# A change to a kernel

A Trainium2 kernel in raw Bass. Each change is traced through the code before it is run; then its result is given, and at the end why.

## The inputs

From the reference program:

~~~python
D_MODEL = 1024
BATCH = 1
SEQ = 512
DEPTH = 2
DEC_BATCH = 8
DEC_SEQ = 8
PAST_LEN = 4096
PAGE_SIZE = 128
D_MIX = D_MODEL
D_HALF = D_MIX // 2
LRU_HEADS = 8
LRU_HEAD_DIM = D_HALF // LRU_HEADS
LRU_CONV = 4
RG_C = 8.0
SC_CONV = 3
FFN_CONV = 3
D_FF = 2816
N_IN = 5 * D_HALF
EPS = 1e-6
kernel_name = "hybrid_rglru_shortconv_convffn_step"
_drawn_inputs = setup_inputs
def setup_inputs(seed: int = 0) -> dict:
    key = jax.random.key(seed)
    ks = iter(jax.random.split(key, 40))
    nrm = lambda shape, s: jax.random.normal(next(ks), shape, jnp.float32) * s
    d = {}
    d["x_prompt"] = nrm((BATCH, SEQ, D_MODEL), 1.0)
    d["x_sample"] = nrm((DEC_BATCH, DEC_SEQ, D_MODEL), 1.0)
    d["c_prompt"] = nrm((BATCH, D_MODEL), 1.0)
    d["c_sample"] = nrm((DEC_BATCH, D_MODEL), 1.0)
    d["state_lru_h"] = nrm((DEPTH, DEC_BATCH, D_HALF), 0.5)
    d["state_lru_conv"] = nrm((DEPTH, DEC_BATCH, LRU_CONV - 1, D_HALF), 0.5)
    d["state_sc_conv"] = nrm((DEPTH, DEC_BATCH, SC_CONV - 1, D_HALF), 0.5)
    d["state_ffn_conv"] = nrm((DEPTH, DEC_BATCH, FFN_CONV - 1, D_FF), 0.5)
    d["w_ada"] = nrm((DEPTH, D_MODEL, 6 * D_MODEL), 0.5 * D_MODEL ** -0.5)
    d["b_ada"] = nrm((DEPTH, 6 * D_MODEL), 0.01)
    d["norm1_g"] = 1.0 + nrm((DEPTH, D_MODEL), 0.01)
    d["norm2_g"] = 1.0 + nrm((DEPTH, D_MODEL), 0.01)
    d["w_in"] = nrm((DEPTH, D_MODEL, N_IN), D_MODEL ** -0.5)
    d["lru_conv_w"] = nrm((DEPTH, LRU_CONV, D_HALF), LRU_CONV ** -0.5)
    d["lru_conv_b"] = nrm((DEPTH, D_HALF), 0.01)
    d["lru_wa"] = nrm((DEPTH, LRU_HEADS, LRU_HEAD_DIM, LRU_HEAD_DIM), LRU_HEAD_DIM ** -0.5)
    d["lru_ba"] = nrm((DEPTH, D_HALF), 0.01)
    d["lru_wx"] = nrm((DEPTH, LRU_HEADS, LRU_HEAD_DIM, LRU_HEAD_DIM), LRU_HEAD_DIM ** -0.5)
    d["lru_bx"] = nrm((DEPTH, D_HALF), 0.01)
    u = jax.random.uniform(next(ks), (DEPTH, D_HALF), jnp.float32, 0.9, 0.999)
    a0 = u ** (1.0 / RG_C)
    d["lru_lambda"] = jnp.log(a0) - jnp.log1p(-a0)
    d["sc_conv_w"] = nrm((DEPTH, SC_CONV, D_HALF), SC_CONV ** -0.5)
    d["w_out"] = nrm((DEPTH, D_MIX, D_MODEL), D_MIX ** -0.5)
    d["ffn_w_up"] = nrm((DEPTH, D_MODEL, 2 * D_FF), D_MODEL ** -0.5)
    d["ffn_conv_w"] = nrm((DEPTH, FFN_CONV, D_FF), FFN_CONV ** -0.5)
    d["ffn_w_down"] = nrm((DEPTH, D_FF, D_MODEL), D_FF ** -0.5)
    d["final_g"] = 1.0 + nrm((D_MODEL,), 0.01)
    return d
def setup_inputs(seed=0):
    import zlib
    import numpy as np
    out = dict(_drawn_inputs(seed))
    spreads = {}
    factors = {'norm1_g': 3.772,
     'norm2_g': 26.719,
     'lru_ba': 43.319,
     'lru_bx': 30.467,
     'final_g': 31.062,
     'lru_conv_b': 4.554}
    for name, (base, spread) in spreads.items():
        noise = np.random.default_rng([zlib.crc32(name.encode()), seed]).standard_normal(out[name].shape)
        drawn = base * np.exp(spread * noise) if base else spread * noise
        out[name] = __import__('jax').numpy.asarray(drawn.astype(out[name].dtype))
    for name, factor in factors.items():
        out[name] = (out[name] * factor).astype(out[name].dtype)
    return out
~~~

## The kernel

This version passes the check below. Parts that the changes do not touch are left out, as marked.

~~~python
from contextlib import ExitStack
import concourse.bass as bass
from concourse import mybir
F32 = mybir.dt.float32
F32R = mybir.dt.float32r
ALU = mybir.AluOpType
ACT = mybir.ActivationFunctionType
P = 128
EPS = 1e-6
RG_C = 8.0
def hybrid_trunk_kernel(nc, a, o):
    L, D = a["w_ada"].shape[:2]
    SEQ = a["x_prompt"].shape[1]
    NB, TS = a["x_sample"].shape[:2]
    DH = a["lru_lambda"].shape[1]
    DFF = a["ffn_conv_w"].shape[2]
    HD = a["lru_wa"].shape[2]
    KX, KH, KF = D // P, DH // P, DFF // P
    HALF = (SEQ + NB * TS) // 2
    HP, HB = SEQ // 2, NB // 2
    HS = HALF - HP
    TOK = 2 * HALF
    PADS = 3
    SB0, SW = PADS + SEQ, PADS + TS
    PADW = SB0 + NB * SW
    NJ = 1 + NB
    GROUPS = [8, 8, KF - 16]
    NST_ = NB * TS
    assert (KX, KH, KF, HALF, NJ) == (8, 4, 22, 288, 9)
    V_BADA, V_N1, V_N2, V_CW, V_CB, V_BA, V_BX, V_LAM, V_SW = 0, 48, 56, 64, 80, 84, 88, 92, 96
    V_FW, V_SH, V_SLC, V_SSC, V_SF, V_SP, V_NSP, VN = 108, 174, 206, 302, 366, 718, 722, 726
    VT = [(0, 108, 4, 0), (1, 98, 4, 108), (2, 96, 4, 206), (3, 64, 4, 302),
          (4, 128, 5, 0), (5, 128, 5, 128), (6, 96, 5, 256)]
    N_LCS, N_SCS, N_HS, N_LCP, N_SCP, N_HP, N_FP, N_FS, NN = 0, 96, 160, 192, 204, 212, 216, 260, 612
    NST = [(0, 96), (96, 96), (192, 68), (260, 128), (388, 128), (516, 96)]
    NSO = [("lru_conv_s", 0, 0, 96, 0), ("sc_conv_s", 1, 0, 64, 0), ("lru_h_s", 1, 64, 32, 0),
# ... lines 37 to 39 left out
    T_CS, T_HS, T_BS, T_GL, T_WOUT = 4, 8, 12, 16, 20
    T_UP, T_DN = [28, 52, 76], [44, 68, 88]
    TL, PL = 96, 48
    MOD_SH1, MOD_G1, MOD_SH2, MOD_SC2, MOD_G2 = 0, 16, 24, 32, 40
    MOD_SC1 = 8
    with ExitStack() as ctx:
        def sb(name, shape, dt=F32):
            return ctx.enter_context(nc.sbuf_tensor(name, shape, dt))
        def sem(name):
            return ctx.enter_context(nc.semaphore(name))
        X = sb("X", [P, KX, 2, HALF])
        NH = sb("norm_hi", [P, KX, 2, HALF], F32R)
        NL = sb("norm_lo", [P, KX, 2, HALF], F32R)
        MH = sb("mid_hi", [P, 8, 2, HALF], F32R)
        ML = sb("mid_lo", [P, 8, 2, HALF], F32R)
        RAW = sb("w_raw", [P, 2, 8, 256])
        WH = sb("w_hi", [P, 2, 8, 256], F32R)
        WL = sb("w_lo", [P, 2, 8, 256], F32R)
        AW = sb("ada_w", [P, 2048])
        CT = sb("silu_c", [P, KX, 32])
        VEC = sb("vec", [P, L, VN])
        CUR = sb("vec_now", [P, VN])
        MOD = sb("mod", [P, 6 * KX, NJ])
        GS = sb("gain", [P, KX, NJ])
        BNEXT = sb("bias_next", [P, 16])
        ADS = sb("ada_rows", [P, 512])
        BLK = sb("gate_w", [P, 2, KH, P])
        IDN = sb("ident", [P, P])
        ONE = sb("ones", [P, P])
        AVG = sb("avg", [P, 1])
        EPST = sb("eps", [P, 1])
        STD = sb("std", [P, 6])
        RST = sb("rstd", [P, 6])
        FG = sb("final_gain", [P, KX])
        NS = sb("new_states", [P, NN])
        SMALL = sb("small", [P, 160])
        XTMP = sb("x_tmp", [P, 2, NST_])
        WORK = sb("work", [P, 15 * PADW])
        def wk(i):
            return WORK[:, i * PADW:(i + 1) * PADW]
        CIN = [wk(0), wk(1)]
        XC = [wk(2 + c) for c in range(KH)]
        Z = [wk(6 + c) for c in range(KH)]
        TR, TI, TT = wk(10), wk(11), wk(12)
        HID = [wk(13), wk(14)]
        UC, GE = [wk(2), wk(3)], [wk(4), wk(5)]
        ACC = wk(14)[:, 0:TOK]
        SQ = [wk(11)[:, 0:TOK], wk(12)[:, 0:TOK]]
        SQ0 = [NS[:, 0:TOK], CUR[:, 0:TOK]]
        RSS = wk(4)[:, 0:TOK]
        T1 = [wk(3)[:, 0:TOK], wk(5)[:, 0:TOK]]
        DIAG = WORK[:, 13 * PADW:13 * PADW + 6 * P].rearrange("p (i n) -> p i n", i=6)
        NSR = WORK[:, 7 * PADW:7 * PADW + 6 * P].rearrange("p (i n) -> p i n", i=6)
        XROW = WORK[:, 0:6 * D].rearrange("p (a n) -> p a n", a=6)
        VROW = WORK[:, 6 * D:6 * D + 15 * P].rearrange("p (a n) -> p a n", a=15)
        RAWF = [RAW[:, i].rearrange("p k n -> p (k n)") for i in range(2)]
        EARLY = [(AW[:], None), (RAWF[0], None), (RAWF[1], None), (WORK[:, 0:2048], None), (WORK[:, 2048:4096], None),
                 (WORK[:, 4096:6144], None), (AW[:], 0), (WORK[:, 0:2048], 3)]
        YROW = [RAW[:, i // 2].rearrange("p k n -> p (k n)")[:, (i % 2) * D:(i % 2 + 1) * D] for i in range(4)] \
            + [AW[:, 0:D], AW[:, D:2 * D]]
        PS = ctx.enter_context(nc.psum_tensor("ps", [P, 8, 512], F32))
        B_R, B_I, B_MISC, B_ADA = 4, 5, 6, 7
        def halves(t):
            return t[:, 0:TOK].rearrange("p (h n) -> p h n", h=2)
        def pr(t3):
            return t3[:, :, 0:HP]
        def sm(t3):
            return t3[:, :, HP:HALF].rearrange("p h (b t) -> p h b t", t=TS)
        def pp(t):
            return t[:, PADS:SB0].rearrange("p (h n) -> p h n", h=2)
        def spad(t):
            return t[:, SB0:PADW].rearrange("p (b n) -> p b n", b=NB)
        def sp4(t):
            return t[:, SB0:PADW].rearrange("p (h b n) -> p h b n", h=2, b=HB)[:, :, :, PADS:SW]
        def slot(s):
            return PS[:, 2 * s:2 * s + 2, 0:HALF]
        def perseq(v):
            return v.rearrange("p (h b u) -> p h b u", h=2, u=1).broadcast_to([P, 2, HB, TS])
        def token_tiles():
            return [(i, i // 2, (i % 2) * P, P) if i < 4 else (i, i - 4, HP, HS) for i in range(6)]
# ... lines 120 to 124 left out
        ada_rows_ready, ada_cols_done, mod_ready = sem("ada_rows_ready"), sem("ada_cols_done"), sem("mod_ready")
# ... lines 126 to 129 left out
        norm_f, norm_hi, norm_ready = sem("norm_f"), sem("norm_hi_ready"), sem("norm_ready")
        x_ready, sq_ready, acc_ready = sem("x_ready"), sem("sq_ready"), sem("acc_ready")
        stat_done, std_ready, diag_ready, rs_done = sem("stat_done"), sem("std_ready"), sem("diag_ready"), sem("rs_done")
        ns_ready, ns_rows, ns_out = sem("ns_ready"), sem("ns_rows"), sem("ns_out")
        dve_step, act_step, pool_step = sem("dve_step"), sem("act_step"), sem("pool_step")
        c_in, v_in, x_in, ident_ready = sem("c_in"), sem("v_in"), sem("x_in"), sem("ident_ready")
        c_cols, c_sig, c_ready, v_cols, v_ready = sem("c_cols"), sem("c_sig"), sem("c_ready"), sem("v_cols"), sem("v_ready")
        x_cols, lam_e = sem("x_cols"), sem("lam_e")
        y_gain, y_cols, y_out = sem("y_gain"), sem("y_cols"), sem("y_out")
        y_rows = [sem("y_rows_act"), sem("y_rows_dve")]
        early_full = [sem(f"early_full{k}") for k in range(KX)]
        t1_ready, rs_copied, ns_read = sem("t1_ready"), sem("rs_copied"), sem("ns_read")
        NVEC = 16 * L
        block = ctx.enter_context(nc.Block())
        def done(l, t):
            return l * TL + t + 5
        def read(l, t):
            return l * (TL // 2) + t // 2 + 2
        @block.sync
        def _(sp):
            for r, src in ((0, a["c_prompt"]), (8, a["c_sample"])):
                src = src.rearrange("b (k p) -> (b k) p", p=P)
                sp.dma_start(VROW[r:r + src.shape[0], 14, :], src).then_inc(c_in, 16)
            sp.dma_start(VROW[72:80, 14, :], a["final_g"].rearrange("(k p) -> k p", p=P)).then_inc(c_in, 16)
            sp.dma_start(XROW[:, 0:4, :], a["x_prompt"][0].rearrange("(a p) n -> p a n", p=P)).then_inc(x_in, 16)
            xs = a["x_sample"].rearrange("b t n -> (b t) n")
            for h in range(2):
                sp.dma_start(XROW[0:HS, 4 + h, :], xs[h * HS:(h + 1) * HS, :]).then_inc(x_in, 16)
            ada0 = a["w_ada"][0].rearrange("(k p) c -> k p c", p=P)
            for k, (dst, after) in enumerate(EARLY):
                if k == 3:
                    sp.wait_ge(x_cols, KX)
                if after is not None:
                    sp.wait_ge(ada_slices, after + 2)
                sp.dma_start(dst, ada0[k, :, 0:2048]).then_inc(early_full[k], 16)
            sp.wait_ge(ada_slices, 4)
            def load(p, s, src):
                src = src.rearrange("o (k p) c -> p (o k) c", p=P)
                sp.wait_ge(lo_done, p + 1)
                sp.dma_start(RAW[:, s, 0:src.shape[1], :], src).then_inc(raw_full[s], 16)
            with sp.Fori(0, L) as l:
                n = 0
                for c0 in (0, 3 * DH, 4 * DH, 2 * DH, DH):
                    for s in range(2):
                        load(l * PL + n, s, a["w_in"][bass.ds(l, 1), :, c0 + 256 * s:c0 + 256 * s + 256])
                        n += 1
                for j in range(4):
                    load(l * PL + n, j % 2, a["w_out"][bass.ds(l, 1), :, 256 * j:256 * j + 256])
                    n += 1
                for g, K in enumerate(GROUPS):
                    with sp.Fori(0, K // 2) as q:
                        for s in range(2):
                            load(l * PL + q * 2 + (n + s), s,
                                 a["ffn_w_up"][bass.ds(l, 1), :, bass.ds(q * 256 + (8 * g * P + s * DFF), 256)])
                    n += K
                    for j in range(4):
                        load(l * PL + n, j % 2,
                             a["ffn_w_down"][bass.ds(l, 1), 8 * g * P:(8 * g + K) * P, 256 * j:256 * j + 256])
                        n += 1
                assert n == PL
            ys = o["y_sample"].rearrange("b t n -> (b t) n")
            for i, h, t0, w in token_tiles():
                sp.wait_ge(y_rows[i % 2], i // 2 + 1)
                dst = o["y_prompt"][0, i * P:(i + 1) * P, :] if i < 4 else ys[h * HS:(h + 1) * HS, :]
                sp.dma_start(dst, YROW[i][0:w, :]).then_inc(y_out, 16)
            sp.wait_ge(y_out, 16 * 6)
        @block.gpsimd
        def _(pool):
            nc.gpsimd.memset(IDN[:], 0.0).then_inc(pool_step, 1)
            pool.wait_ge(pool_step, 1)
            nc.gpsimd.affine_select(out=IDN[:], in_=IDN[:], compare_op=ALU.not_equal, fill=1.0, base=0,
                                    pattern=[[-1, P]], channel_multiplier=1).then_inc(ident_ready, 1)
            nc.gpsimd.memset(ONE[:], 1.0).then_inc(ident_ready, 1)
            nc.gpsimd.memset(AVG[:], 1.0 / D).then_inc(ident_ready, 1)
            nc.gpsimd.memset(EPST[:], EPS).then_inc(ident_ready, 1)
            nc.gpsimd.memset(BLK[:], 0.0).then_inc(pool_step, 1)
            def ada_load(n, l, r, k):
                chunk = l * KX + k
                pool.wait_ge(ada_slices, n + 1)
                pool.dma_start(AW[:], a["w_ada"].rearrange("l (k p) c -> (l k) p c", p=P)
                               [bass.ds(chunk, 1), :, r * 2048:(r + 1) * 2048]
                               .rearrange("o p c -> p (o c)")).then_inc(ada_w_full, 16)
            pool.wait_ge(pool_step, 2)
            with pool.Fori(0, L) as l:
                pool.wait_ge(gate_done, l * 8 + 1)
                for m, w in enumerate(("lru_wa", "lru_wx")):
                    for q in range(2):
                        src = a[w][bass.ds(l, 1)].rearrange("o (c q) i j -> q i (o c) j", q=2)[q]
                        pool.dma_start(BLK[q * HD:(q + 1) * HD, m, :, q * HD:(q + 1) * HD], src).then_inc(blk_full, 16)
                after = l * -1 + (L - 1)
                for i, (lr, r) in enumerate(((l, 1), (l, 2), (after, 0))):
                    with pool.Fori(0, KX) as k:
                        ada_load(l * 24 + k + (8 + 8 * i), lr, r, k)
        @block.tensor
        def _(pe):
            T = nc.tensor
            pe.sem_inc(tile_done, 4)
            pe.sem_inc(ada_slices, 1)
            pe.sem_inc(gate_done, 1)
            def chunk(i, s, k, xh, xl, start, stop):
                r, c = i // 2, (i % 2) * P
                for h in range(2):
                    out = PS[:, 2 * s + h, 0:HALF]
                    T.matmul(out, WH[:, r, k, c:c + P], xh[:, k, h, :], start=start, stop=False)
                    T.matmul(out, WH[:, r, k, c:c + P], xl[:, k, h, :], start=False, stop=False)
                    last = T.matmul(out, WL[:, r, k, c:c + P], xh[:, k, h, :], start=False, stop=stop)
                return last
            def tile(pair, i, xh, xl, order, ready=None):
                if i % 2 == 0:
                    pe.wait_ge(lo_done, pair + (i // 2 + 3))
                pe.wait_ge(psum_free[i % 2], pair + (i // 2 + 1))
                for j, k in enumerate(order):
                    if ready is not None:
                        pe.wait_ge(ready[0], ready[1] + (j + 1))
                    last = chunk(i, i % 2, k, xh, xl, j == 0, j == len(order) - 1)
                last.then_inc(tile_done, 1)
# ... lines 246 to 262 left out
            def ada_slice(n, k):
                src = EARLY[k][0] if n is None else AW
                if n is None:
                    pe.wait_ge(early_full[k], 16)
                else:
                    pe.wait_ge(ada_w_full, (n - KX) * 16 + 16)
                for g in range(4):
                    last = T.matmul(PS[32 * g:32 * g + 32, B_ADA, :], CT[:, k, :], src[:, g * 512:(g + 1) * 512],
                                    start=(k == 0), stop=(k == KX - 1))
                last.then_inc(ada_slices, 1)
            def ada_turn(m):
                pe.wait_ge(ada_rows_ready, m)
                for q in range(4):
                    last = T.transpose(PS[:, B_MISC, q * P:(q + 1) * P], ADS[:, q * P:(q + 1) * P], IDN[:])
                last.then_inc(ada_cols_done, 1)
            def norm_stats(m):
                pe.wait_ge(acc_ready, m)
                for i, h, t0, w in token_tiles():
                    last = T.matmul(PS[0:w, B_ADA, i:i + 1], ACC[:, h * HALF + t0:h * HALF + t0 + w], AVG[:],
                                    start=True, stop=True)
                last.then_inc(stat_done, 1)
            def norm_spread(m):
                pe.wait_ge(diag_ready, m)
                for i, h, t0, w in token_tiles():
                    last = T.matmul(PS[:, 6 + h, t0:t0 + w], ONE[0:w, :], DIAG[0:w, i, 0:w], start=True, stop=True)
                last.then_inc(rs_done, 1)
# ... lines 289 to 300 left out
            pe.wait_ge(std_ready, 1)
            for k in range(KX):
                ada_slice(None, k)
                if k == 3:
                    pe.wait_ge(v_in, 16 * NVEC)
                    for l in range(L):
                        if l:
                            pe.wait_ge(v_ready, 2 * l)
                        for i, n, b, c in VT:
                            last = T.transpose(PS[:, b, c:c + n], VROW[0:n, 7 * l + i, :], IDN[0:n, 0:n])
# ... lines 311 to 383 left out
        @block.scalar
        def _(act):
            A = nc.scalar.activation
            act.sem_inc(ns_out, 16)
            for l in range(L):
                def rows(name):
                    return a[name][l].rearrange("(k p) -> k p", p=P)
                fs = a["state_ffn_conv"][l].rearrange("b k (c p) -> (b k c) p", p=P)
                for i, r, src in (
                        (0, V_BADA, rows("b_ada")), (0, V_N1, rows("norm1_g")), (0, V_N2, rows("norm2_g")),
                        (0, V_CW, a["lru_conv_w"][l].rearrange("k (c p) -> (k c) p", p=P)),
                        (0, V_CB, rows("lru_conv_b")), (0, V_BA, rows("lru_ba")), (0, V_BX, rows("lru_bx")),
                        (0, V_LAM, rows("lru_lambda")),
                        (0, V_SW, a["sc_conv_w"][l].rearrange("k (c p) -> (k c) p", p=P)),
                        (1, 0, a["ffn_conv_w"][l].rearrange("k (c p) -> (k c) p", p=P)),
                        (1, V_SH - V_FW, a["state_lru_h"][l].rearrange("b (c p) -> (b c) p", p=P)),
                        (2, 0, a["state_lru_conv"][l].rearrange("b k (c p) -> (b k c) p", p=P)),
                        (3, 0, a["state_sc_conv"][l].rearrange("b k (c p) -> (b k c) p", p=P)),
                        (4, 0, fs[0:128]), (5, 0, fs[128:256]), (6, 0, fs[256:352])):
                    act.dma_start(VROW[r:r + src.shape[0], 7 * l + i, :], src).then_inc(v_in, 16)
            def split(l, n, q=0):
                s = n % 2
                act.wait_ge(raw_full[s], l * (8 * PL) + q * 16 + 16 * (n // 2 + 1))
                act.wait_ge(tile_done, l * TL + q * 4 + (2 * n + 2))
                A(WH[:, s], RAW[:, s], ACT.Copy).then_inc(hi_done, 1)
            def ada_rows(m, first=False):
                act.wait_ge(ada_slices, m * 8 + 1)
                if not first:
                    act.wait_ge(ada_cols_done, m - 1)
                A(ADS[:], PS[:, B_ADA, :], ACT.Copy).then_inc(ada_rows_ready, 1)
            def std(m):
                act.wait_ge(stat_done, m)
                A(STD[:, 0:4], PS[:, B_ADA, 0:4], ACT.Sqrt, bias=EPST[:])
                A(STD[0:HS, 4:6], PS[0:HS, B_ADA, 4:6], ACT.Sqrt, bias=EPST[0:HS, :]).then_inc(std_ready, 1)
            def square(n, m, sq=SQ):
                act.wait_ge(x_ready, n + (m + 1))
                A(halves(sq[m % 2]), X[:, m], ACT.Square).then_inc(sq_ready, 1)
            def norm_round(m, n, sh):
                act.wait_ge(t1_ready, n + 1)
                A(halves(RSS), PS[:, 6:8, 0:HALF], ACT.Copy).then_inc(rs_copied, 1)
                for k in range(KX):
                    act.wait_ge(t1_ready, n + (k + 1))
                    A(pr(NH[:, k]), pr(halves(T1[k % 2])), ACT.Identity, scale=GS[:, k, 0:1], bias=MOD[:, sh + k, 0:1])
                    act.wait_ge(norm_f, n + (k + 1))
                    A(NH[:, k, :, HP:HALF], halves(HID[k % 2])[:, :, HP:HALF], ACT.Copy).then_inc(norm_hi, 1)
            act.wait_ge(c_cols, 1)
            A(SMALL[:, 0:72], PS[:, B_MISC, 0:72], ACT.Sigmoid).then_inc(c_sig, 1)
            for k in range(KX):
                square(0, k, SQ0)
            std(1)
            for l in range(L):
# ... lines 435 to 438 left out
            for l in range(L):
                A(SMALL[:, 80 + 4 * l:84 + 4 * l], VEC[:, l, V_LAM:V_LAM + 4], ACT.Abs).then_inc(act_step, 1)
            act.wait_ge(act_step, L)
            A(SMALL[:, 88:96], SMALL[:, 80:88], ACT.Exp, scale=-1.0).then_inc(lam_e, 1)
            ada_rows(1, first=True)
            with act.Fori(0, L) as l:
                split(l, 0)
                split(l, 1)
                norm_round(l * 2 + 1, l * 16, MOD_SH1)
                for c in range(KH):
                    act.wait_ge(tile_done, done(l, c))
                    if c >= 2:
                        act.wait_ge(xc_ready, l * 4 + (c - 1))
                    A(pp(CIN[c % 2]), pr(slot(c)), ACT.Copy)
                    A(sp4(CIN[c % 2]), sm(slot(c)), ACT.Copy).then_inc(psum_free[c % 2], 1)
                    if c == 1:
                        split(l, 2)
                split(l, 3)
                act.wait_ge(ns_out, l * (16 * len(NSO)) + 16)
                for c in range(KH):
                    act.wait_ge(tile_done, done(l, T_CS + c))
                    A(pp(Z[c]), pr(slot(c % 2)), ACT.Copy)
# ... lines 461 to 478 left out
                def sc_round(c):
                    act.wait_ge(psum_free[c % 2], read(l, T_BS + c))
                    A(MH[:, 4 + c], halves(HID[c % 2]), ACT.Copy).then_inc(prod_hi, 1)
# ... lines 482 to 533 left out
                for g, K in enumerate(GROUPS):
# ... lines 535 to 545 left out
                    else:
                        act.preload_act_table(ACT.Sqrt)
                        for m in range(KX):
                            square(l * 16 + 16, m)
                            if m in (1, 3):
                                split(l, nd + 2 + m // 2)
                            if m == 4:
                                act.wait_ge(ns_rows, l + 1)
                                for i, (c0, n) in enumerate(NST):
                                    A(NSR[0:n, i, :], PS[0:n, B_MISC if i < 4 else B_R, (i % 4) * P:(i % 4 + 1) * P],
                                      ACT.Copy).then_inc(ns_read, 1)
                        std(l * 2 + 3)
                        act.wait_ge(ns_read, l * 6 + 6)
                        for name, i, r, n, r0 in NSO:
                            dst = o["new_" + name][bass.ds(l, 1)]
                            dst = dst.rearrange("o b (c p) -> (o b c) p", p=P) if len(dst.shape) == 3 else \
                                dst.rearrange("o b k (c p) -> (o b k c) p", p=P)
                            act.dma_start(dst[r0:r0 + n], NSR[r:r + n, i, :]).then_inc(ns_out, 16)
                    made += K
            for i, h, t0, w in token_tiles():
                s = i % 3
                if i % 2 == 0:
                    act.wait_ge(y_cols, i + 1)
                    act.wait_ge(diag_ready, 2 * L + 1)
                    A(YROW[i][0:w].rearrange("p (b n) -> p b n", b=2), PS[0:w, 2 * s:2 * s + 2, :], ACT.Copy,
                      scale=RST[0:w, i:i + 1]).then_inc(y_rows[0], 1)
            act.wait_ge(ns_out, 16 * L * len(NSO) + 16)
        @block.vector
        def _(dve):
            V = nc.vector
            class Steps:
                base, n = 0, 0
                def __call__(self, ins):
                    ins.then_inc(dve_step, 1)
                    self.n += 1
                    dve.wait_ge(dve_step, self.base + self.n)
# ... lines 582 to 585 left out
            def split(l, n, q=0):
                s = n % 2
                dve.wait_ge(hi_done, l * PL + q * 2 + (n + 1))
                V.tensor_tensor(WL[:, s], RAW[:, s], WH[:, s].bitcast(F32), ALU.subtract).then_inc(lo_done, 1)
            def low(dst_lo, src, hi, signal):
                V.tensor_tensor(dst_lo, src, hi.bitcast(F32), ALU.subtract).then_inc(signal, 1)
            def product(row, g2, g4, src, signal):
                V.tensor_tensor(pr(halves(row)), g2, pr(src), ALU.mult)
                V.tensor_tensor(sm(halves(row)), g4, sm(src), ALU.mult).then_inc(signal, 1)
            def modulation(m, c0, bias):
                dve.wait_ge(ada_cols_done, m)
                out = MOD[:, c0:c0 + 16, :].rearrange("p (g q) j -> p g q j", g=4)
                src = PS[:, B_MISC, :].rearrange("p (q g j) -> p g q j", q=4, g=4)[:, :, :, 0:NJ]
                b = bias.rearrange("p (g q u) -> p g q u", g=4, u=1).broadcast_to([P, 4, 4, NJ])
                V.tensor_tensor(out, src, b, ALU.add).then_inc(mod_ready, 1)
            def gains(c0, v):
                step(V.tensor_scalar(GS[:], MOD[:, c0:c0 + KX, :], 1.0, None, ALU.add))
                g = CUR[:, v:v + KX].rearrange("p (k u) -> p k u", u=1).broadcast_to([P, KX, NJ])
                step(V.tensor_tensor(GS[:], GS[:], g, ALU.mult))
            def sum_square(n, m, sq=SQ):
                dve.wait_ge(sq_ready, n + (m + 1))
                if m == 0:
                    ins = V.tensor_copy(ACC, sq[0])
                else:
                    ins = V.tensor_tensor(ACC, ACC, sq[m % 2], ALU.add)
                if m < KX - 1:
                    step(ins)
                else:
                    ins.then_inc(acc_ready, 1)
            def rstd(m):
                dve.wait_ge(std_ready, m)
                step(V.reciprocal(RST[:], STD[:]))
                V.tensor_tensor(DIAG, IDN[:].rearrange("p (u n) -> p u n", u=1).broadcast_to([P, 6, P]),
                                RST[:].rearrange("p (i u) -> p i u", u=1).broadcast_to([P, 6, P]),
                                ALU.mult).then_inc(diag_ready, 1)
            def normalise(m, n, sh):
                def scaled(k):
                    rs = PS[:, 6:8, 0:HALF] if k == 0 else halves(RSS)
                    V.tensor_tensor(halves(T1[k % 2]), X[:, k], rs, ALU.mult).then_inc(t1_ready, 1)
                    dve.wait_ge(t1_ready, n + (k + 1))
                dve.wait_ge(rs_done, m)
                scaled(0)
                for k in range(KX):
                    f, t = halves(HID[k % 2]), halves(T1[k % 2])
                    V.tensor_tensor(sm(f), sm(t), perseq(GS[:, k, 1:NJ]), ALU.mult)
                    step(V.tensor_scalar(pr(f), pr(t), GS[:, k, 0:1], MOD[:, sh + k, 0:1], ALU.mult, ALU.add))
                    V.tensor_tensor(sm(f), sm(f), perseq(MOD[:, sh + k, 1:NJ]), ALU.add).then_inc(norm_f, 1)
                    if 0 < k < KX - 1:
                        scaled(k + 1)
                    dve.wait_ge(norm_hi, n + (k + 1))
                    low(NL[:, k], halves(HID[k % 2]), NH[:, k], norm_ready)
                    if k == 0:
                        dve.wait_ge(rs_copied, m)
                        scaled(1)
            def residual(wait, s, xm, mod, free, signal=None):
                dve.wait_ge(tile_done, wait)
                V.scalar_tensor_tensor(out=pr(xm), in0=pr(slot(s)), scalar=mod(0, 1), in1=pr(xm),
                                       op0=ALU.mult, op1=ALU.add)
                tmp = XTMP[:, s].rearrange("p (h b t) -> p h b t", h=2, t=TS)
                V.tensor_tensor(tmp, sm(slot(s)), perseq(mod(1, NJ)), ALU.mult).then_inc(psum_free[s], 1)
                dve.wait_ge(psum_free[s], free)
                ins = V.tensor_tensor(sm(xm), sm(xm), tmp, ALU.add)
                if signal is None:
                    step(ins)
                else:
                    ins.then_inc(signal, 1)
            def conv3(out, row, w):
                step(V.tensor_scalar(out[:, PADS:], row[:, PADS:], w(2), None, ALU.mult))
                for k in range(2):
                    ins = V.scalar_tensor_tensor(out=out[:, PADS:], in0=row[:, k + 1:PADW - 2 + k], scalar=w(k),
                                                 in1=out[:, PADS:], op0=ALU.mult, op1=ALU.add)
                    if k == 0:
                        step(ins)
                return ins
# ... lines 660 to 686 left out
                step(V.scalar_tensor_tensor(out=m0, in0=q0, scalar=2.0, in1=m0, op0=ALU.mult, op1=ALU.add))
                step(V.tensor_scalar(VEC[:, l, V_SP:V_SP + 4], m0, RG_C, None, ALU.mult))
                step(V.tensor_scalar(VEC[:, l, V_NSP:V_NSP + 4], m0, -RG_C, None, ALU.mult))
            modulation(1, MOD_SH1, VEC[:, 0, 0:16])
            dve.wait_ge(ada_slices, KX + 1)
            for row in CIN + [TR, TI]:
                step(V.memset(row[:, 0:PADS], 0.0))
            for row in Z + [TR, TI]:
                step(V.memset(spad(row)[:, :, 0:PADS], 0.0))
            before = step.n
            with dve.Fori(0, L) as l:
                step.base, step.n = l * DVE_STEPS + before, 0
                after = l * -1 + (L - 1)
                step(V.tensor_copy(CUR[:], VEC[:, bass.ds(l, 1), :].rearrange("p o n -> p (o n)")))
                dve.wait_ge(mod_ready, l * 3 + 1)
                gains(MOD_SC1, V_N1)
                split(l, 0)
                split(l, 1)
                normalise(l * 2 + 1, l * 16, MOD_SH1)
                slc = CUR[:, V_SLC:V_SLC + 96].rearrange("p (b k c) -> p b k c", k=3, c=KH)
                nlcs = NS[:, N_LCS:N_LCS + 96].rearrange("p (b k c) -> p b k c", k=3, c=KH)
# ... lines 708 to 723 left out
                    if c == 1:
                        split(l, 2)
                split(l, 3)
                dve.wait_ge(ns_out, l * (16 * len(NSO)) + 16)
                ssc = CUR[:, V_SSC:V_SSC + 64].rearrange("p (b k c) -> p b k c", k=2, c=KH)
                for c in range(KH):
                    step(V.memset(Z[c][:, 0:PADS], 0.0))
# ... lines 731 to 733 left out
                def c_times_h(c):
                    s = c % 2
                    dve.wait_ge(psum_free[s], read(l, T_CS + c))
                    dve.wait_ge(tile_done, done(l, T_HS + c))
                    V.tensor_tensor(pp(Z[c]), pp(Z[c]), pr(slot(s)), ALU.mult)
                    V.tensor_tensor(sp4(Z[c]), sp4(Z[c]), sm(slot(s)), ALU.mult).then_inc(psum_free[s], 1)
                    dve.wait_ge(psum_free[s], read(l, T_HS + c))
                    V.tensor_copy(NS[:, N_SCP:N_SCP + 8].rearrange("p (k c) -> p k c", c=KH)[:, :, c], Z[c][:, SB0 - 2:SB0])
                    V.tensor_copy(NS[:, N_SCS:N_SCS + 64].rearrange("p (b k c) -> p b k c", k=2, c=KH)[:, :, :, c],
                                  spad(Z[c])[:, :, SW - 2:SW])
                def lru_m2(c):
                    dve.wait_ge(lru_act, l * 8 + (2 * c + 1))
                    step(V.tensor_tensor(CIN[1][:, PADS:], TR[:, PADS:], TR[:, PADS:], ALU.mult))
                    V.scalar_tensor_tensor(out=TT[:, PADS:], in0=CIN[1][:, PADS:], scalar=1.0, in1=TT[:, PADS:],
                                           op0=ALU.add, op1=ALU.mult).then_inc(m2_ready, 1)
                    step(V.tensor_tensor(TI[:, PADS:], TI[:, PADS:], XC[c][:, PADS:], ALU.mult))
# ... lines 750 to 762 left out
                def short_conv(c):
                    s = c % 2
                    step(conv3(CIN[0], Z[c], lambda k: CUR[:, V_SW + 4 * k + c:V_SW + 4 * k + c + 1]))
                    dve.wait_ge(tile_done, done(l, T_BS + c))
                    product(HID[s], pp(CIN[0]), sp4(CIN[0]), slot(s), psum_free[s])
                    dve.wait_ge(prod_hi, l * 30 + (c + 1))
                    low(ML[:, 4 + c], halves(HID[s]), MH[:, 4 + c], mid_ready)
# ... lines 770 to 841 left out
                for g, K in enumerate(GROUPS):
# ... lines 843 to 869 left out
                    else:
                        V.tensor_copy(XTMP[:, 0, 0:1], NS[:, 0:1]).then_inc(ns_ready, 1)
                        dve.wait_ge(ns_ready, l + 1)
                        split(l, nd + 1)
                        for m in range(KX):
                            residual(done(l, T_DN[g] + m), m % 2, X[:, m], lambda a_, b_, m=m: MOD[:, MOD_G2 + m, a_:b_],
                                     read(l, T_DN[g] + m), x_ready)
                            if m:
                                sum_square(l * 16 + 16, m - 1)
                            if m in (1, 3):
                                split(l, nd + 2 + m // 2)
                        sum_square(l * 16 + 16, KX - 1)
                        rstd(l * 2 + 3)
                    made += K
                assert step.n == DVE_STEPS, step.n
            step.base, step.n = L * DVE_STEPS + before, 0
            for k in range(KX):
# ... lines 887 to 893 left out
UP_STEPS = 6
DVE_STEPS = 180
_OUT = ["y_prompt", "y_sample", "new_lru_h_p", "new_lru_conv_p", "new_sc_conv_p", "new_ffn_conv_p",
        "new_lru_h_s", "new_lru_conv_s", "new_sc_conv_s", "new_ffn_conv_s"]
_INS = ["x_prompt", "x_sample", "c_prompt", "c_sample", "state_lru_h", "state_lru_conv", "state_sc_conv",
# ... lines 899 to 901 left out
def kernel(**inputs):
# ... lines 903 to 907 left out
    for name in _INS:
        arrays["in_" + name] = x = np.ascontiguousarray(inputs[name])
        a[name] = nc.dram_tensor("in_" + name, x.shape, mybir.dt.from_np(x.dtype), kind="ExternalInput").ap()
    L, DB, _, DH = inputs["state_lru_conv"].shape
    DFF = inputs["state_ffn_conv"].shape[3]
# ... lines 913 to 915 left out
    for name, shape in zip(_OUT, shapes):
        o[name] = nc.dram_tensor("out_" + name, tuple(shape), F32, kind="ExternalOutput").ap()
# ... lines 918 to 921 left out
~~~

## The check

Each version is built for the chip and then run in the instruction-level simulator with its race detector on. The run must end, and the outputs must be finite and agree with the reference within bounds. A version can fail by a data race, a semaphore race, a deadlock, NaN or inf, wrong values, a read of memory that it has not written, or a refusal by the build. The simulator fills memory that was never written with NaN and refuses most reads of bytes that still belong to an earlier tile.

## Change 1, to the kernel above

~~~diff
--- before.py
+++ after.py
@@ -130,21 +130,38 @@
         norm_f, norm_hi, norm_ready = sem("norm_f"), sem("norm_hi_ready"), sem("norm_ready")
         x_ready, sq_ready, acc_ready = sem("x_ready"), sem("sq_ready"), sem("acc_ready")
         stat_done, std_ready, diag_ready, rs_done = sem("stat_done"), sem("std_ready"), sem("diag_ready"), sem("rs_done")
-        ns_ready, ns_rows, ns_out = sem("ns_ready"), sem("ns_rows"), sem("ns_out")
+        ns_ready, ns_rows, ns_out, ns_stored = sem("ns_ready"), sem("ns_rows"), sem("ns_out"), sem("ns_stored")
         dve_step, act_step, pool_step = sem("dve_step"), sem("act_step"), sem("pool_step")
-        c_in, v_in, x_in, ident_ready = sem("c_in"), sem("v_in"), sem("x_in"), sem("ident_ready")
+        c_in, x_in, ident_ready = sem("c_in"), sem("x_in"), sem("ident_ready")
         c_cols, c_sig, c_ready, v_cols, v_ready = sem("c_cols"), sem("c_sig"), sem("c_ready"), sem("v_cols"), sem("v_ready")
         x_cols, lam_e = sem("x_cols"), sem("lam_e")
         y_gain, y_cols, y_out = sem("y_gain"), sem("y_cols"), sem("y_out")
         y_rows = [sem("y_rows_act"), sem("y_rows_dve")]
         early_full = [sem(f"early_full{k}") for k in range(KX)]
+        v_in = [sem(f"v_in{l}") for l in range(L)]
         t1_ready, rs_copied, ns_read = sem("t1_ready"), sem("rs_copied"), sem("ns_read")
-        NVEC = 16 * L
+        NVEC = 16
         block = ctx.enter_context(nc.Block())
         def done(l, t):
             return l * TL + t + 5
         def read(l, t):
             return l * (TL // 2) + t // 2 + 2
+        def vectors(engine, l):
+            def rows(name):
+                return a[name][l].rearrange("(k p) -> k p", p=P)
+            fs = a["state_ffn_conv"][l].rearrange("b k (c p) -> (b k c) p", p=P)
+            for i, r, src in (
+                    (0, V_BADA, rows("b_ada")), (0, V_N1, rows("norm1_g")), (0, V_N2, rows("norm2_g")),
+                    (0, V_CW, a["lru_conv_w"][l].rearrange("k (c p) -> (k c) p", p=P)),
+                    (0, V_CB, rows("lru_conv_b")), (0, V_BA, rows("lru_ba")), (0, V_BX, rows("lru_bx")),
+                    (0, V_LAM, rows("lru_lambda")),
+                    (0, V_SW, a["sc_conv_w"][l].rearrange("k (c p) -> (k c) p", p=P)),
+                    (1, 0, a["ffn_conv_w"][l].rearrange("k (c p) -> (k c) p", p=P)),
+                    (1, V_SH - V_FW, a["state_lru_h"][l].rearrange("b (c p) -> (b c) p", p=P)),
+                    (2, 0, a["state_lru_conv"][l].rearrange("b k (c p) -> (b k c) p", p=P)),
+                    (3, 0, a["state_sc_conv"][l].rearrange("b k (c p) -> (b k c) p", p=P)),
+                    (4, 0, fs[0:128]), (5, 0, fs[128:256]), (6, 0, fs[256:352])):
+                engine.dma_start(VROW[r:r + src.shape[0], 7 * l + i, :], src).then_inc(v_in[l], 16)
         @block.sync
         def _(sp):
             for r, src in ((0, a["c_prompt"]), (8, a["c_sample"])):
@@ -167,9 +184,11 @@
                 src = src.rearrange("o (k p) c -> p (o k) c", p=P)
                 sp.wait_ge(lo_done, p + 1)
                 sp.dma_start(RAW[:, s, 0:src.shape[1], :], src).then_inc(raw_full[s], 16)
+            for s in range(2):
+                load(s, s, a["w_in"][0:1, :, 256 * s:256 * s + 256])
             with sp.Fori(0, L) as l:
-                n = 0
-                for c0 in (0, 3 * DH, 4 * DH, 2 * DH, DH):
+                n = 2
+                for c0 in (3 * DH, 4 * DH, 2 * DH, DH):
                     for s in range(2):
                         load(l * PL + n, s, a["w_in"][bass.ds(l, 1), :, c0 + 256 * s:c0 + 256 * s + 256])
                         n += 1
@@ -187,6 +206,9 @@
                              a["ffn_w_down"][bass.ds(l, 1), 8 * g * P:(8 * g + K) * P, 256 * j:256 * j + 256])
                         n += 1
                 assert n == PL
+                after = l * -1 + (L - 1)
+                for s in range(2):
+                    load(l * PL + (n + s), s, a["w_in"][bass.ds(after, 1), :, 256 * s:256 * s + 256])
             ys = o["y_sample"].rearrange("b t n -> (b t) n")
             for i, h, t0, w in token_tiles():
                 sp.wait_ge(y_rows[i % 2], i // 2 + 1)
@@ -195,6 +217,7 @@
             sp.wait_ge(y_out, 16 * 6)
         @block.gpsimd
         def _(pool):
+            pool.sem_inc(ns_stored, 1)
             nc.gpsimd.memset(IDN[:], 0.0).then_inc(pool_step, 1)
             pool.wait_ge(pool_step, 1)
             nc.gpsimd.affine_select(out=IDN[:], in_=IDN[:], compare_op=ALU.not_equal, fill=1.0, base=0,
@@ -202,6 +225,8 @@
             nc.gpsimd.memset(ONE[:], 1.0).then_inc(ident_ready, 1)
             nc.gpsimd.memset(AVG[:], 1.0 / D).then_inc(ident_ready, 1)
             nc.gpsimd.memset(EPST[:], EPS).then_inc(ident_ready, 1)
+            for l in range(1, L):
+                vectors(pool, l)
             nc.gpsimd.memset(BLK[:], 0.0).then_inc(pool_step, 1)
             def ada_load(n, l, r, k):
                 chunk = l * KX + k
@@ -220,6 +245,14 @@
                 for i, (lr, r) in enumerate(((l, 1), (l, 2), (after, 0))):
                     with pool.Fori(0, KX) as k:
                         ada_load(l * 24 + k + (8 + 8 * i), lr, r, k)
+                pool.wait_ge(ns_read, l * 6 + 6)
+                for name, i, r, n, r0 in NSO:
+                    dst = o["new_" + name][bass.ds(l, 1)]
+                    dst = dst.rearrange("o b (c p) -> (o b c) p", p=P) if len(dst.shape) == 3 else \
+                        dst.rearrange("o b k (c p) -> (o b k c) p", p=P)
+                    pool.dma_start(dst[r0:r0 + n], NSR[r:r + n, i, :]).then_inc(ns_out, 16)
+                pool.wait_ge(ns_out, l * (16 * len(NSO)) + 16 * len(NSO))
+                pool.sem_inc(ns_stored, 1)
         @block.tensor
         def _(pe):
             T = nc.tensor
@@ -301,9 +334,9 @@
             pe.wait_ge(std_ready, 1)
             for k in range(KX):
                 ada_slice(None, k)
-                if k == 3:
-                    pe.wait_ge(v_in, 16 * NVEC)
+                if k == 2:
                     for l in range(L):
+                        pe.wait_ge(v_in[l], 16 * NVEC)
                         if l:
                             pe.wait_ge(v_ready, 2 * l)
                         for i, n, b, c in VT:
@@ -384,23 +417,7 @@
         @block.scalar
         def _(act):
             A = nc.scalar.activation
-            act.sem_inc(ns_out, 16)
-            for l in range(L):
-                def rows(name):
-                    return a[name][l].rearrange("(k p) -> k p", p=P)
-                fs = a["state_ffn_conv"][l].rearrange("b k (c p) -> (b k c) p", p=P)
-                for i, r, src in (
-                        (0, V_BADA, rows("b_ada")), (0, V_N1, rows("norm1_g")), (0, V_N2, rows("norm2_g")),
-                        (0, V_CW, a["lru_conv_w"][l].rearrange("k (c p) -> (k c) p", p=P)),
-                        (0, V_CB, rows("lru_conv_b")), (0, V_BA, rows("lru_ba")), (0, V_BX, rows("lru_bx")),
-                        (0, V_LAM, rows("lru_lambda")),
-                        (0, V_SW, a["sc_conv_w"][l].rearrange("k (c p) -> (k c) p", p=P)),
-                        (1, 0, a["ffn_conv_w"][l].rearrange("k (c p) -> (k c) p", p=P)),
-                        (1, V_SH - V_FW, a["state_lru_h"][l].rearrange("b (c p) -> (b c) p", p=P)),
-                        (2, 0, a["state_lru_conv"][l].rearrange("b k (c p) -> (b k c) p", p=P)),
-                        (3, 0, a["state_sc_conv"][l].rearrange("b k (c p) -> (b k c) p", p=P)),
-                        (4, 0, fs[0:128]), (5, 0, fs[128:256]), (6, 0, fs[256:352])):
-                    act.dma_start(VROW[r:r + src.shape[0], 7 * l + i, :], src).then_inc(v_in, 16)
+            vectors(act, 0)
             def split(l, n, q=0):
                 s = n % 2
                 act.wait_ge(raw_full[s], l * (8 * PL) + q * 16 + 16 * (n // 2 + 1))
@@ -419,15 +436,16 @@
                 act.wait_ge(x_ready, n + (m + 1))
                 A(halves(sq[m % 2]), X[:, m], ACT.Square).then_inc(sq_ready, 1)
             def norm_round(m, n, sh):
-                act.wait_ge(t1_ready, n + 1)
-                A(halves(RSS), PS[:, 6:8, 0:HALF], ACT.Copy).then_inc(rs_copied, 1)
                 for k in range(KX):
                     act.wait_ge(t1_ready, n + (k + 1))
+                    if k == 1:
+                        A(halves(RSS), PS[:, 6:8, 0:HALF], ACT.Copy).then_inc(rs_copied, 1)
                     A(pr(NH[:, k]), pr(halves(T1[k % 2])), ACT.Identity, scale=GS[:, k, 0:1], bias=MOD[:, sh + k, 0:1])
                     act.wait_ge(norm_f, n + (k + 1))
                     A(NH[:, k, :, HP:HALF], halves(HID[k % 2])[:, :, HP:HALF], ACT.Copy).then_inc(norm_hi, 1)
             act.wait_ge(c_cols, 1)
             A(SMALL[:, 0:72], PS[:, B_MISC, 0:72], ACT.Sigmoid).then_inc(c_sig, 1)
+            act.preload_act_table(ACT.Sqrt)
             for k in range(KX):
                 square(0, k, SQ0)
             std(1)
@@ -440,10 +458,10 @@
                 A(SMALL[:, 80 + 4 * l:84 + 4 * l], VEC[:, l, V_LAM:V_LAM + 4], ACT.Abs).then_inc(act_step, 1)
             act.wait_ge(act_step, L)
             A(SMALL[:, 88:96], SMALL[:, 80:88], ACT.Exp, scale=-1.0).then_inc(lam_e, 1)
+            split(0, 0)
+            split(0, 1)
             ada_rows(1, first=True)
             with act.Fori(0, L) as l:
-                split(l, 0)
-                split(l, 1)
                 norm_round(l * 2 + 1, l * 16, MOD_SH1)
                 for c in range(KH):
                     act.wait_ge(tile_done, done(l, c))
@@ -454,7 +472,7 @@
                     if c == 1:
                         split(l, 2)
                 split(l, 3)
-                act.wait_ge(ns_out, l * (16 * len(NSO)) + 16)
+                act.wait_ge(ns_stored, l + 1)
                 for c in range(KH):
                     act.wait_ge(tile_done, done(l, T_CS + c))
                     A(pp(Z[c]), pr(slot(c % 2)), ACT.Copy)
@@ -549,18 +567,15 @@
                             square(l * 16 + 16, m)
                             if m in (1, 3):
                                 split(l, nd + 2 + m // 2)
+                            if m == 6:
+                                split(l, PL)
                             if m == 4:
                                 act.wait_ge(ns_rows, l + 1)
                                 for i, (c0, n) in enumerate(NST):
                                     A(NSR[0:n, i, :], PS[0:n, B_MISC if i < 4 else B_R, (i % 4) * P:(i % 4 + 1) * P],
                                       ACT.Copy).then_inc(ns_read, 1)
                         std(l * 2 + 3)
-                        act.wait_ge(ns_read, l * 6 + 6)
-                        for name, i, r, n, r0 in NSO:
-                            dst = o["new_" + name][bass.ds(l, 1)]
-                            dst = dst.rearrange("o b (c p) -> (o b c) p", p=P) if len(dst.shape) == 3 else \
-                                dst.rearrange("o b k (c p) -> (o b k c) p", p=P)
-                            act.dma_start(dst[r0:r0 + n], NSR[r:r + n, i, :]).then_inc(ns_out, 16)
+                        split(l, PL + 1)
                     made += K
             for i, h, t0, w in token_tiles():
                 s = i % 3
@@ -569,7 +584,6 @@
                     act.wait_ge(diag_ready, 2 * L + 1)
                     A(YROW[i][0:w].rearrange("p (b n) -> p b n", b=2), PS[0:w, 2 * s:2 * s + 2, :], ACT.Copy,
                       scale=RST[0:w, i:i + 1]).then_inc(y_rows[0], 1)
-            act.wait_ge(ns_out, 16 * L * len(NSO) + 16)
         @block.vector
         def _(dve):
             V = nc.vector
@@ -620,7 +634,7 @@
                                 ALU.mult).then_inc(diag_ready, 1)
             def normalise(m, n, sh):
                 def scaled(k):
-                    rs = PS[:, 6:8, 0:HALF] if k == 0 else halves(RSS)
+                    rs = PS[:, 6:8, 0:HALF] if k < 2 else halves(RSS)
                     V.tensor_tensor(halves(T1[k % 2]), X[:, k], rs, ALU.mult).then_inc(t1_ready, 1)
                     dve.wait_ge(t1_ready, n + (k + 1))
                 dve.wait_ge(rs_done, m)
@@ -630,13 +644,12 @@
                     V.tensor_tensor(sm(f), sm(t), perseq(GS[:, k, 1:NJ]), ALU.mult)
                     step(V.tensor_scalar(pr(f), pr(t), GS[:, k, 0:1], MOD[:, sh + k, 0:1], ALU.mult, ALU.add))
                     V.tensor_tensor(sm(f), sm(f), perseq(MOD[:, sh + k, 1:NJ]), ALU.add).then_inc(norm_f, 1)
-                    if 0 < k < KX - 1:
+                    if k < KX - 1:
+                        if k == 1:
+                            dve.wait_ge(rs_copied, m)
                         scaled(k + 1)
                     dve.wait_ge(norm_hi, n + (k + 1))
                     low(NL[:, k], halves(HID[k % 2]), NH[:, k], norm_ready)
-                    if k == 0:
-                        dve.wait_ge(rs_copied, m)
-                        scaled(1)
             def residual(wait, s, xm, mod, free, signal=None):
                 dve.wait_ge(tile_done, wait)
                 V.scalar_tensor_tensor(out=pr(xm), in0=pr(slot(s)), scalar=mod(0, 1), in1=pr(xm),
@@ -687,21 +700,21 @@
                 step(V.scalar_tensor_tensor(out=m0, in0=q0, scalar=2.0, in1=m0, op0=ALU.mult, op1=ALU.add))
                 step(V.tensor_scalar(VEC[:, l, V_SP:V_SP + 4], m0, RG_C, None, ALU.mult))
                 step(V.tensor_scalar(VEC[:, l, V_NSP:V_NSP + 4], m0, -RG_C, None, ALU.mult))
+            split(0, 0)
+            split(0, 1)
             modulation(1, MOD_SH1, VEC[:, 0, 0:16])
             dve.wait_ge(ada_slices, KX + 1)
             for row in CIN + [TR, TI]:
                 step(V.memset(row[:, 0:PADS], 0.0))
             for row in Z + [TR, TI]:
                 step(V.memset(spad(row)[:, :, 0:PADS], 0.0))
+            step(V.tensor_copy(CUR[:], VEC[:, 0, :]))
+            dve.wait_ge(mod_ready, 1)
+            gains(MOD_SC1, V_N1)
             before = step.n
             with dve.Fori(0, L) as l:
                 step.base, step.n = l * DVE_STEPS + before, 0
                 after = l * -1 + (L - 1)
-                step(V.tensor_copy(CUR[:], VEC[:, bass.ds(l, 1), :].rearrange("p o n -> p (o n)")))
-                dve.wait_ge(mod_ready, l * 3 + 1)
-                gains(MOD_SC1, V_N1)
-                split(l, 0)
-                split(l, 1)
                 normalise(l * 2 + 1, l * 16, MOD_SH1)
                 slc = CUR[:, V_SLC:V_SLC + 96].rearrange("p (b k c) -> p b k c", k=3, c=KH)
                 nlcs = NS[:, N_LCS:N_LCS + 96].rearrange("p (b k c) -> p b k c", k=3, c=KH)
@@ -724,7 +737,7 @@
                     if c == 1:
                         split(l, 2)
                 split(l, 3)
-                dve.wait_ge(ns_out, l * (16 * len(NSO)) + 16)
+                dve.wait_ge(ns_stored, l + 1)
                 ssc = CUR[:, V_SSC:V_SSC + 64].rearrange("p (b k c) -> p b k c", k=2, c=KH)
                 for c in range(KH):
                     step(V.memset(Z[c][:, 0:PADS], 0.0))
@@ -871,15 +884,19 @@
                         V.tensor_copy(XTMP[:, 0, 0:1], NS[:, 0:1]).then_inc(ns_ready, 1)
                         dve.wait_ge(ns_ready, l + 1)
                         split(l, nd + 1)
+                        step(V.tensor_copy(CUR[:], VEC[:, bass.ds(after, 1), :].rearrange("p o n -> p (o n)")))
+                        dve.wait_ge(mod_ready, l * 3 + 4)
+                        gains(MOD_SC1, V_N1)
                         for m in range(KX):
                             residual(done(l, T_DN[g] + m), m % 2, X[:, m], lambda a_, b_, m=m: MOD[:, MOD_G2 + m, a_:b_],
                                      read(l, T_DN[g] + m), x_ready)
                             if m:
                                 sum_square(l * 16 + 16, m - 1)
-                            if m in (1, 3):
+                            if m in (1, 3, 6):
                                 split(l, nd + 2 + m // 2)
                         sum_square(l * 16 + 16, KX - 1)
                         rstd(l * 2 + 3)
+                        split(l, PL + 1)
                     made += K
                 assert step.n == DVE_STEPS, step.n
             step.base, step.n = L * DVE_STEPS + before, 0
~~~

### Trace

1. Hunks in order.
- Semaphores: `ns_stored` added; `v_in` split per layer, `NVEC` 256/16 = 16 each.
- `vectors(engine, l)`: the sixteen VROW loads as a helper.
- sync: w_in loads 0 and 1 hoisted; the loop starts at n = 2 and ends with loads p = l*48+48 and +49 from `after`.
- gpsimd: `sem_inc(ns_stored, 1)`, layer-1 vectors, state stores from NSR, wait on `ns_out`, increment.
- tensor: vector transposes after slice 2 instead of 3.
- scalar: layer-0 vectors; RSS copy moved to k == 1; Sqrt preload; `split(0,0)`, `split(0,1)` hoisted; `split(l, PL)` at m == 6; `split(l, PL + 1)` after `std`; stores and final wait removed.
- vector: `scaled(1)` reads PSUM banks 6 and 7; splits, CUR copy and gains hoisted; the same for the next layer at the layer's end; `m in (1, 3, 6)`; `split(l, PL + 1)` after `rstd`.

2. Do the vector loads still complete before use? There are sixteen DMAs per layer, each `.then_inc(v_in[l], 16)`, so each semaphore ends at 256, and PE waits `16 * NVEC` = 256. Only the full total passes, so every transfer has landed. `EARLY` slots 3 to 5 occupy WORK columns 0 to 6143 and VROW begins at 6*D = 6144, so the slice reads and VROW stay apart. Layer 1 also waits `v_ready`, 2; its producers are partly omitted, but nothing printed there needs slice 3.

3. Are RAW buffers free for the hoisted loads? sync waits `ada_slices` 4: one initial increment plus slices 0, 1 and 2, and slices 1 and 2 are the readers of RAWF. Loads 0 and 1 wait `lo_done` 1 and 2. Tile 0 waits `lo_done` 3 for split 0, so the starting credit is 2, given in omitted code. Scalar `split(0,0)` needs `raw_full[0]` 16 and `tile_done` 2 against an initial 4. No cycle appears in the prologue: splits precede `ada_rows(1)` on scalar and `modulation(1)` on vector, and sync depends on neither.

4. State stores. `ns_stored` is 1 at start, and 2 after the pool has seen `ns_out` reach 16*len(NSO). The waits are `l + 1`: 1 for layer 0, 2 for layer 1. NSR is therefore read out before Z reuses wk(7). At l = 1 the pool waits for the doubled total, which also replaces scalar's removed final wait. The stores begin after `ns_read` 6, then 12. The pool owes PE only ada loads before this point, and these are issued earlier in its trip.

5. Normalisation. Scalar's RSS copy waits `t1_ready` n+2, so both vector reads of banks 6 and 7 (`scaled(0)`, `scaled(1)`) have finished, and no ACT/DVE bank collision arises. Vector waits `rs_copied` m before `scaled(2)`. Could these two wait on each other? At k = 1 vector issues `norm_f` n+2 and then waits; scalar at k = 1 needs only `t1_ready` n+2 before the copy. It proceeds. T1 reuse: `scaled(2)` overwrites T1[0], whose scalar reader at k = 0 is covered by `norm_hi` n+1, waited in vector's trip 0. `scaled(1)` in trip 0 writes T1[1], which has no reader yet in this normalisation.

6. Step counts. The loop loses one CUR copy and two gains steps, and gains the same three at the end: 180 holds. The prologue steps come before `before = step.n`. `mod_ready` l*3+4 is 4, then 7: one initial modulation and three per layer.

7. Weight split numbering at layer end. Loads per layer: 10 + 4 + 8 + 4 + 8 + 4 + 6 = 44 before the last four, so the last down projection starts at 44, matching T_DN[2] = 88 = 2*44. The definition of `nd` is left out, but the printed earlier code ends each layer with `nd + 1`, `nd + 2` (m = 1) and `nd + 3` (m = 3), and the count per layer must reach split 47, since the old next trip waits `hi_done` 49. Hence nd = 44.
Scalar's list: m = 1 gives 46, m = 3 gives 47, m = 6 gives `split(l, PL)` = 48, and after `std` comes 49.
Vector's list: m = 1 gives 44+2+0 = 46; m = 3 gives 44+2+1 = 47; m = 6 gives 44+2+3 = 49. Is that the intended 48? It is not: `m // 2` is 3 for m = 6, and 48 would need 2. Vector then calls 49 again after `rstd`.

8. Consequence, at l = 0. Vector at m = 6 has issued `residual` 6 (`x_ready` 7) and `sum_square` 5, then executes `dve.wait_ge(hi_done, l * PL + q * 2 + (n + 1))` = 50.
Scalar: after 47, `hi_done` stands at 48. At m = 6 `square` passes on `x_ready` 7, then split 48 waits `raw_full[0]` 400 = 16*25. Load 48 waits `lo_done` 49, that is credit 2 plus splits 0 to 46, which is met. Its `tile_done` wait is 98 = tile 93, already met by residual 6's wait on tile 94. `hi_done` becomes 49.
Scalar next reaches `square(16, 7)`, waiting `x_ready` n+8. The eighth x_ready of this residual comes from `residual` at m = 7, behind vector's blocked wait.

9. Can anything else bring `hi_done` to 50? Its printed producer is the scalar split, and split 49 lies behind `std(3)`, which needs `stat_done`, hence `acc_ready` from vector's final `sum_square`. That too is behind the wait. The cycle is vector on `hi_done` 50, scalar on `x_ready`. Queue depth does not help, because both waits are in program order on their engines.

10. Remaining places. Scalar's split 49 would wait `tile_done` 100, tile 95, a proper last reader of WH slot 1. The early CUR overwrite follows the last printed use of the layer's conv weights; parts of that code are omitted. GS was last read by scalar in the second normalisation, covered by `norm_hi`.

11. Weighing. The stall is certain on every schedule in the first layer's last group. Even if it were avoided, slot 0's WL would lack split 48, but that is never reached. No earlier race is shown by printed lines. Forecast: a deadlock between the vector and scalar engines.

Verdict before the run: it deadlocks (chance of passing: 3 in 100).

### Result

The version deadlocked.

~~~text
DeadlockException: Deadlock detected!
simulate(): machine quiescent with 31 timeline(s) still parked — deadlock:
  Core 0: DVE waits for ACT, ACT waits for DVE.
  The program has branches, so an instruction said to be still to come may never run.
  Core 0: DVE is stuck at I-7242 (TensorTensor, kernel.py:603): hi_done (Sem105) is 49 and must be >= 50. ACT I-4503 (Activation, kernel.py:425) adds 1 on each pass of its loop, and ACT is stuck in that loop at I-5185; 33 more instructions would add to it.
  Core 0: ACT 
~~~

## Trying a fix

Steps 7 to 9 found it: the message's DVE wait, `hi_done` 49 against 50, is `split` 49 issued at m = 6 while ACT has finished only split 48. The vector call must be `split(l, PL)`, as ACT's is; changing ACT instead would omit WL's split 48.

~~~diff
--- before.py
+++ after.py
@@ -893,6 +893,8 @@
                             if m:
                                 sum_square(l * 16 + 16, m - 1)
-                            if m in (1, 3, 6):
+                            if m in (1, 3):
                                 split(l, nd + 2 + m // 2)
+                            if m == 6:
+                                split(l, PL)
                         sum_square(l * 16 + 16, KX - 1)
                         rstd(l * 2 + 3)
~~~

Vector now waits for `hi_done` 49 at m = 6, which scalar supplies after `square` 6, and takes split 49 once after `rstd`. Both lists are then 46, 47, 48, 49, so `lo_done` counts each split once and the next layer's tile 0 gets its WL. The early CUR copy and the `mod_ready` l*3+4 wait rest partly on left-out lines; their risk is small beside the matched counts. Chance of passing: 88 in 100.

The patched version passed the check.

The run confirms that the deadlock is gone and that the check passes; the patched version was not run on a chip. The patch cures the fault: vector's splits are each made once, in scalar's order. It adds no order beyond the change's intent and gives up neither the hoisted splits nor any overlap the change set out to create. The forecast leaned on left-out lines for the early `CUR` copy and the `mod_ready` wait, and said so.

## Why change 1 failed

The rule comes from the code: a wait cannot be met by an increment that itself depends on instructions behind that wait. Before the change, vector used the formula only at m = 1 and m = 3, and the next layer's first two splits stood at the loop's top on both engines, so neither list ran ahead.

A chip would hang too, since these are real semaphore waits in program order on two engines; that was not run. The Trainium skill's page on debugging hangs lists unsatisfiable semaphore waits as a usual cause.

The trace in hindsight. The forecast was right, and by the real cause. Step 7 decided it by evaluating `m // 2` at m = 6, and steps 8 and 9 closed the cycle.

Step 8's "`residual` 6 (`x_ready` 7)" holds only as a count from the base. At l = 0 the base is 16, so the semaphore's value is 23, the one `square(16, 6)` waits for. The conclusion stands. Step 4's "The pool owes PE only ada loads" is too narrow: the same trip issues the gate-weight loads into `BLK` (`blk_full`). They too are issued before the stores, so nothing changes.

The recount agrees for `raw_full[0]` 400, `lo_done` 49 and `tile_done` 98 and 100.

Step 7 inferred `nd` = 44, whose definition is left out; the 50 in the message agrees with it. Step 2 on `v_ready` and step 10 on the early `CUR` overwrite rested partly on left-out lines. The patched version keeps both arrangements and passed the check.

To carry over. When a loop's index set grows and an index formula such as `nd + 2 + m // 2` serves it, evaluate the formula at the added trip and list both engines' sequences side by side, then check that the increment awaited does not lie behind the waiting engine's own later work.
